# A change to a kernel

A Trainium2 kernel in raw Bass. Each change is traced through the code before it is run; then its result is given, and at the end why.

## The inputs

From the reference program:

~~~python
D_MODEL = 1024
BATCH = 1
SEQ = 256
DEPTH = 2
CONV_CH = D_MODEL // 2
CONV_WIDTH = 31
NSA_HEADS = 8
NSA_KV_HEADS = 2
HEAD_DIM = (D_MODEL // 2) // NSA_HEADS
CMP_BLOCK = 32
CMP_STRIDE = 16
CMP_HIDDEN = 256
SEL_BLOCK = 64
SEL_TOP_N = 16
WINDOW = 512
Q_BLOCK = 128
FORCE_SCORE = 1e4
SHORT_CONV_WIDTH = 3
MEM_LEN = 256
XA_HEADS = 4
XA_HEAD_DIM = D_MODEL // XA_HEADS
N_GROUPS = 4
EXPERTS_PER_GROUP = 8
N_EXPERTS = N_GROUPS * EXPERTS_PER_GROUP
EXPERT_HIDDEN = D_MODEL // 2
EXPERT_TOP_K = 2
DISPATCH_ROWS = 256
DN_ALPHA = (2 * DEPTH) ** 0.25
DN_BETA = (8 * DEPTH) ** -0.25
LN_EPS = 1e-5
NEG_INF = -1e30
KV_COLS = NSA_KV_HEADS * HEAD_DIM
EVEN_SPLIT_SIZES = (CONV_CH, CONV_CH, NSA_HEADS * HEAD_DIM, KV_COLS, KV_COLS, KV_COLS, KV_COLS, KV_COLS, KV_COLS, 3 * NSA_HEADS)
EVEN_IN_COLS = sum(EVEN_SPLIT_SIZES)
kernel_name = 'hybrid_conformer_nsa_shortconv_hmoe'
~~~

The reference program's inputs, by name, type and shape:

~~~text
x: float32 [1, 256, 1024]
mem: float32 [1, 256, 1024]
mem_wk: float32 [1024, 1024]
mem_wv: float32 [1024, 1024]
ev_w_in: float32 [1, 1024, 2328]
ev_conv_w: float32 [1, 31, 512]
ev_conv_b: float32 [1, 512]
ev_cnorm_g: float32 [1, 512]
ev_cnorm_b: float32 [1, 512]
ev_cmp_pe_k: float32 [1, 32, 64]
ev_cmp_w1_k: float32 [1, 2048, 256]
ev_cmp_w2_k: float32 [1, 256, 64]
ev_cmp_pe_v: float32 [1, 32, 64]
ev_cmp_w1_v: float32 [1, 2048, 256]
ev_cmp_w2_v: float32 [1, 256, 64]
ev_w_out: float32 [1, 1024, 1024]
od_w_in: float32 [1, 1024, 3072]
od_conv_w: float32 [1, 3, 1024]
od_w_out: float32 [1, 1024, 1024]
ln_mix_g: float32 [2, 1024]
ln_mix_b: float32 [2, 1024]
xa_wq: float32 [2, 1024, 1024]
xa_wo: float32 [2, 1024, 1024]
ln_xa_g: float32 [2, 1024]
ln_xa_b: float32 [2, 1024]
moe_wg: float32 [2, 1024, 4]
moe_bg: float32 [2, 4]
moe_we: float32 [2, 1024, 4, 8]
moe_be: float32 [2, 4, 8]
moe_w1: float32 [2, 32, 1024, 512]
moe_w3: float32 [2, 32, 1024, 512]
moe_w2: float32 [2, 32, 512, 1024]
ln_ffn_g: float32 [2, 1024]
ln_ffn_b: float32 [2, 1024]
~~~

## The kernel

This version passes the check below. Parts that the changes do not touch are left out, as marked.

~~~python
import math
from contextlib import ExitStack
import concourse.bass as bass
from concourse import mybir
F32 = mybir.dt.float32
BF16 = mybir.dt.bfloat16
U32 = mybir.dt.uint32
I32 = mybir.dt.int32
ACT = mybir.ActivationFunctionType
ALU = mybir.AluOpType
AX = mybir.AxisListType.X
P = 128
D = 1024
S = 256
TT = S // P
KC = D // P
DEPTH = 2
# ... lines 18 to 26 left out
NG = 4
EPG = 8
NE = NG * EPG
CAP = 32
Q = 4
# ... lines 32 to 39 left out
ALPHA = (2 * DEPTH) ** 0.25
# ... lines 41 to 46 left out
class Steps:
    def __init__(self, eng, sem):
        self.eng, self.sem, self.n = eng, sem, 0
    def mark(self, ins):
        ins.then_inc(self.sem, 1)
        self.n += 1
        return self.n
    def wait(self, n=None):
        self.eng.wait_ge(self.sem, self.n if n is None else n)
    def do(self, ins):
        self.mark(ins)
        self.wait()
def program(nc, T, out):
    ctx = ExitStack()
    with ctx:
        def sb(name, shape, dt=F32):
            return ctx.enter_context(nc.sbuf_tensor(name, shape, dt))
        def sem(name):
            return ctx.enter_context(nc.semaphore(name))
# ... lines 66 to 80 left out
        xT = sb("xT", [P, KC, S])
# ... lines 82 to 98 left out
        scr = sb("scr", [P, 2, S])
# ... lines 100 to 102 left out
        ones = sb("ones", [P, P])
# ... lines 104 to 110 left out
        half = sb("half", [P, TT])
        iota = sb("iota", [P, S + 1])
        eps = sb("eps", [P, 1])
        round_caps = sb("round_caps", [P, ROUNDS])
        u = sb("u", [P, S])
        rows1, rows2 = u[:, 0:P], u[0:C_ALL, P:2 * P]
        cw = sb("cw", [P, TAPS * CC])
        cols = sb("cols", [P, C_ALL])
# ... lines 119 to 124 stand in the diff
        topi = sb("topi", [P, TT, 2, 8], U32)
        topf = sb("topf", [P, TT, 2, 8])
        other = sb("other", [P, TT, NG])
        e01 = sb("e01", [P, TT, 2, NE])
        rs = sb("rs", [P, 8, TT])
        mask = sb("mask", [P, TT, NE])
        place = sb("place", [P, TT, NE])
        gate = sb("gate", [P, TT, NE])
        beyond = sb("beyond", [NE, ROUNDS])
        units_of = sb("units_of", [NE, 1])
        units = sb("units", [1, DEPTH, 2, NE + 1], I32)
        def carve(t, shapes):
            flat = t[:].rearrange({3: "p a b -> p (a b)", 4: "p a b c -> p (a b c)", 5: "p a b c d -> p (a b c d)"}[len(t.shape)])
            at, found = 0, []
            for names, sizes in shapes:
# ... lines 140 to 142 left out
                v_ = flat[:, at:at + n]
# ... lines 144 to 148 left out
        xgT, hid, hidT, th, glu, y, comb, disp, dispg = carve(xT, [
# ... lines 150 to 156 left out
        bn = sb("bn", [P, TT, Q, 6])
        mv = sb("mv", [P, TT, 2])
        rstd = sb("rstd", [P, TT, 1])
# ... lines 160 to 162 left out
        banks = [ctx.enter_context(nc.psum_tensor(f"bank{i}", [P, 512], F32)) for i in range(8)]
# ... lines 164 to 174 left out
        small_loaded = sem("small_loaded")
        bias_loaded = sem("bias_loaded")
# ... lines 177 to 182 left out
        dve_step = sem("dve_step")
# ... lines 184 to 203 left out
        ln_rstd = sem("ln_rstd")
        n_ready = sem("n_ready")
# ... lines 206 to 210 left out
        x_ready = [sem(f"x_ready{t}") for t in range(TT)]
        xT_by_dve = sem("xT_by_dve")
        xT_by_act = sem("xT_by_act")
        gexp_in = sem("gexp_in")
        gexp = sem("gexp")
        eexp_in = sem("eexp_in")
# ... lines 217 to 222 stand in the diff
        units_ready = sem("units_ready")
        class Family:
            def __init__(self, name):
                self.hid_done = sem(f"{name}_hid_done")
                self.tanh_done = sem(f"{name}_tanh_done")
# ... lines 228 to 239 left out
        families = [Family(f"moe{L}") for L in range(DEPTH)]
        slot_of, slot_uses, slot_last = {}, [0] * SLOTS, [None] * SLOTS
        order = []
        bank_of, fills, rotation = {}, [0] * 8, [0]
# ... lines 244 to 246 left out
        def slot(key):
            return slot_ap(slot_of[key][0])
        def wait_loaded(eng, key):
            s, n = slot_of[key]
            eng.wait_ge(loaded[s], 16 * n)
        def claim(pe, key, bank=None):
            b = rotation[0] if bank is None else bank
            if bank is None:
                rotation[0] = (b + 1) % 8
            if fills[b]:
                pe.wait_ge(bank_drained[b], fills[b])
            fills[b] += 1
            bank_of[key] = (b, fills[b])
            return banks[b]
        def filled(ins, key):
            ins.then_inc(bank_filled[bank_of[key][0]], 1)
        def wait_filled(eng, key):
            b, n = bank_of[key]
            eng.wait_ge(bank_filled[b], n)
            return banks[b]
        def drained(ins, key):
            ins.then_inc(bank_drained[bank_of[key][0]], 1)
        def wait_drained(eng, key):
            b, n = bank_of[key]
            eng.wait_ge(bank_drained[b], n)
# ... lines 272 to 278 left out
        def _(sp):
# ... lines 280 to 331 left out
            for L in range(DEPTH):
# ... lines 333 to 380 left out
                for e in range((TURNS - 2) * SETS, NE - SETS):
                    next_expert(e, e % SETS)
                for e in range(NE - SETS, NE):
# ... lines 384 to 387 left out
                at[0] = slots[(NE - SETS) % SETS][0]
            for t in range(TT):
                for done, h in enumerate((1, 0)):
                    hh = slice(512 * h, 512 * (h + 1))
# ... lines 392 to 395 left out
        def _(pe):
            mm = nc.tensor.matmul
            used = [0]
            def release(ins, key):
                assert order[used[0]] == key, (order[used[0]], key)
                used[0] += 1
                ins.then_inc(weights_used, 1)
            def keep_warm(ps, n):
# ... lines 404 to 415 stand in the diff
                    if h == 0:
                        keep_warm(ps, warm)
                        if key[0] == "n":
                            normal(key[1], t)
                    if key[0] == "x":
                        pe.wait_ge(x_loaded[t], 16)
                    for k in range(4):
                        cols_ = src[:, t, :].rearrange("p (q k) -> p k q", k=KC)[:, 4 * h + k, :]
                        ins = nc.tensor.transpose(ps[:, k * P:(k + 1) * P], cols_, ident[:, :])
                    filled(ins, (key, t, h))
            def transposed(key, src):
                for t in range(TT):
                    turned(key, src, t)
            AS_TURNED = [k for c in range(4) for k in (4 + c, c)]
            def fresh_part(i, k, t):
                c, h = k % 4, k // 4
                if c < 3:
                    pe.wait_ge((xT_by_act, xT_by_dve)[h], 3 * (TT * i + t) + c + 1)
                else:
                    wait_drained(pe, (("n", i), t, h))
            def wait_xT(key):
                for t in range(TT):
                    for h in range(2):
                        wait_drained(pe, (key, t, h))
            def by_weight(fresh, wkey, c0, rhs, ps, last):
                w = slot(wkey)[:, 0:KC * last].rearrange("p (k n) -> p k n", k=KC)
                for k in AS_TURNED:
                    if fresh is not None:
                        for t in range(TT):
# ... lines 445 to 451 stand in the diff
                    ws.append(slot(f"{name}{'ab'[h]}").rearrange("p (k n) -> p k n", k=KC))
                for t in range(TT):
                    for h in range(2):
                        ps = claim(pe, ("f", i, t, h))
                        for k in range(KC):
                            ins = mm(ps[:, :], oT[:, k, t * P:(t + 1) * P], ws[h][:, k, :], start=(k == 0), stop=(k == KC - 1))
# ... lines 458 to 463 stand in the diff
            def signal_release(key, tile):
                b, n = bank_of[tile]
                pe.wait_ge(bank_filled[b], n)
                release(pe.nop(), key)
            pe.wait_ge(zero_ready, 1)
# ... lines 469 to 471 left out
            for c in range(CC):
                ps = claim(pe, ("a", c))
                if c == 0:
                    keep_warm(ps, 4)
# ... lines 476 to 478 left out
                by_weight(None, "av", c * P, xT, ps[:, 0:S], 512)
            wait_loaded(pe, "ag")
            for c in range(CC):
                filled(by_weight(None, "ag", c * P, xT, banks[bank_of[("a", c)][0]][:, S:2 * S], 512), ("a", c))
# ... lines 483 to 485 left out
            ps = claim(pe, ("cols",))
            nc.tensor.transpose(ps[:, 0:TAPS * CC], rows1[0:TAPS * CC, :], ident[0:TAPS * CC, 0:TAPS * CC])
            filled(nc.tensor.transpose(ps[:, 128:128 + C_ALL], rows2[0:C_ALL, :], ident[0:C_ALL, 0:C_ALL]), ("cols",))
# ... lines 489 to 624 left out
            pe.wait_ge(small_loaded, 16 * 12)
# ... lines 626 to 641 left out
            for r in range(2):
                ps = claim(pe, ("sc", r))
                rr = slice(r * HD, (r + 1) * HD)
                for t in range(TT):
                    for c in range(CC):
                        ins = mm(ps[:, (t * CC + c) * 16:(t * CC + c) * 16 + NCMP], qT[rr, c, t * P:(t + 1) * P],
                                 k_cmpT[rr, c // 2, 0:NCMP], start=True, stop=True)
                filled(ins, ("sc", r))
# ... lines 650 to 654 left out
            signal_release("mv1", ("mv", 1, 1))
# ... lines 656 to 661 left out
                if c > 0:
                    weigh(c - 1)
                attend(c)
            weigh(CC - 1)
            rotation[0] = 0
# ... lines 667 to 672 stand in the diff
                        for part in "chb":
                            wait_loaded(pe, f"od_{part}{h}")
                        for c in range(4):
                            ps = claim(pe, ("odc", 4 * h + c))
                            by_weight(2 if h == 0 and c == 0 else None, f"od_c{h}", c * P, xT, ps[:, 0:S], 512)
                            filled(by_weight(None, f"od_h{h}", c * P, xT, ps[:, S:2 * S], 512), ("odc", 4 * h + c))
                            ps = claim(pe, ("odb", 4 * h + c))
                            filled(by_weight(None, f"od_b{h}", c * P, xT, ps[:, 0:S], 512), ("odb", 4 * h + c))
                        signal_release(f"od_c{h}", ("odb", 4 * h + 3))
                        release(pe.nop(), f"od_h{h}")
# ... lines 683 to 689 stand in the diff
                    if j % 2 == 0:
                        wait_loaded(pe, wkey)
                    ps = claim(pe, ("xq", L, j))
                    for c in range(2):
                        ins = by_weight(3 * L if j + c == 0 else None, wkey, ((2 * j + c) % 4) * P, xT, ps[:, c * S:(c + 1) * S], 512)
                    filled(ins, ("xq", L, j))
                    if j % 2:
                        signal_release(wkey, ("xq", L, j))
                def xscores(h):
                    wait_drained(pe, ("xq", L, h))
                    ps = claim(pe, ("xs", L, h))
                    for t in range(TT):
                        for c in range(2):
                            ins = mm(ps[:, t * S:(t + 1) * S], qxT[:, 2 * h + c, t * P:(t + 1) * P],
                                     mem_kT[:, 2 * h + c, :], start=(c == 0), stop=(c == 1))
                    filled(ins, ("xs", L, h))
                def xattend(h):
                    pe.wait_ge(prob_ready, 2 * CC + L * XH + h + 1)
                    ps = claim(pe, ("xp", L, h))
# ... lines 709 to 712 left out
                    filled(ins, ("xp", L, h))
                def xweigh(h):
                    wait_drained(pe, ("xp", L, h))
                    ps = claim(pe, ("xo", L, h))
                    for c in range(2):
                        for m in range(2):
                            ins = mm(ps[:, c * S:(c + 1) * S], mem_v[:, m, (2 * h + c) * P:(2 * h + c + 1) * P],
                                     probT[:, h % 2, 0, m, :], start=(m == 0), stop=(m == 1))
                    filled(ins, ("xo", L, h))
                xqueries(0)
                xqueries(1)
                if L == 0:
                    for j in range(4):
                        wait_drained(pe, ("mk", j))
                        wait_drained(pe, ("mv", j % 2, j // 2))
# ... lines 728 to 740 left out
                xweigh(1)
                xattend(3)
                xweigh(2)
                xweigh(3)
                for h in range(XH):
# ... lines 746 to 761 stand in the diff
                    mm(acc[q][:, t * n:(t + 1) * n], residual[:, :], x[:, t, q * n:(q + 1) * n],
                       start=False, stop=False, skip_group_check=True)
                for q in range(Q):
                    mm(acc[q][:, :], zero16[:, 0:P], zero16[:, :], start=True, stop=False, skip_group_check=True)
                pe.wait_ge(x_ready[0], 3 * L + 2)
# ... lines 767 to 769 left out
                ps = claim(pe, ("pos", L))
                pe.wait_ge(bank_drained[7], fills[7])
                pe.wait_ge(mask_ready, TT * (L + 1))
                mm(ps[:, 0:NE], tri[:, :], mask[:, 0, :], start=True, stop=True)
                mm(ps[:, NE:2 * NE], tri[:, :], mask[:, 1, :], start=True, stop=False)
                filled(mm(ps[:, NE:2 * NE], ones[:, :], mask[:, 0, :], start=False, stop=True), ("pos", L))
                bX, b1, _, bY = banks[4:8]
                for t in range(TT):
                    ins = mm(bY[0:NE, 0:ROUNDS], mask[:, t, :], ones[:, 0:ROUNDS], start=(t == 0), stop=(t == TT - 1))
                ins.then_inc(counted, 1)
                pe.wait_ge(x_ready[1], 3 * L + 2)
# ... lines 781 to 785 left out
                qs = [slice(q * CAP, (q + 1) * CAP) for q in range(Q)]
# ... lines 787 to 825 left out
                mm(bY[0:1, 64 + NE:64 + 2 * NE], units_of[:, :], tri[0:NE, 0:NE], start=True, stop=True).then_inc(first_ready, 1)
# ... lines 827 to 874 left out
                for q in range(Q):
                    filled(mm(acc[q][:, 0:8], zero16[:, 0:P], zero16[:, 0:8], start=False, stop=True, skip_group_check=True),
                           ("f", 3 * L + 2, q))
                if L + 1 < DEPTH:
                    turned(("n", 3 * L + 2), x, 0, 14)
                    turned(("n", 3 * L + 2), x, 1, 4)
        def gain(st, v, i, t):
            v.wait_ge(gb_loaded, 32 * (i + 1))
            for h in range(2):
                wait_filled(v, (("n", i), t, h))
            return st.mark(nc.vector.tensor_tensor(x[:, t, :], x[:, t, :], gb[:, 0, :], ALU.mult))
        def gain_bias(st, v, i, t, multiplied=None):
            st.wait(gain(st, v, i, t) if multiplied is None else multiplied)
            nc.vector.tensor_tensor(x[:, t, :], x[:, t, :], gb[:, 1, :], ALU.add).then_inc(x_ready[t], 1)
        def row_rstd(v, i, t, groups):
            nc.vector.bn_aggr(out=mv[:, t, :], in_=bn[:, t, 0:groups, :].rearrange("p a b -> p (a b)")).then_inc(ln_stats, 1)
        def to_xT(st, v, i, t):
            ps = wait_filled(v, (("n", i), t, 1))
            for k in range(4, KC):
                ins = nc.vector.tensor_scalar(xT[:, k, t * P:(t + 1) * P], ps[:, (k - 4) * P:(k - 3) * P],
                                              lngT[:, i, 0, k:k + 1], lngT[:, i, 1, k:k + 1], ALU.mult, ALU.add)
# ... lines 896 to 938 stand in the diff
            return 2 * Q if i == LAST else Q + Q // 2
        def moe_norm_dve(st, v, i):
            L, n = i // 3, D // Q
            def stats(t, qs):
                for q in qs:
                    ps = wait_filled(v, ("f", i, q))
                    nc.vector.bn_stats(out=bn[:, t, q, :], in_=ps[:, t * n:(t + 1) * n]).then_inc(bank_stats, 1)
            def moments(t):
                v.wait_ge(bank_stats, 2 * Q * L + Q * (t + 1))
                row_rstd(v, i, t, Q)
            def shifts(t):
                v.wait_ge(ln_rstd, 2 * i + t + 1)
                nc.vector.scalar_tensor_tensor(out=shift[:, t, :], in0=mv[:, t, 0:1], scalar=-1.0, in1=rstd[:, t, :],
                                               op0=ALU.mult, op1=ALU.mult).then_inc(row_scale[t], 1)
            stats(0, range(Q))
            moments(0)
            stats(1, MOE_ORDER[:2])
            shifts(0)
            stats(1, MOE_ORDER[2:])
            moments(1)
            if i < LAST:
# ... lines 960 to 962 left out
                for q in range(2):
                    ps = banks[bank_of[("f", i, q)][0]]
# ... lines 965 to 967 left out
                    v.sem_inc(bank_drained[bank_of[("f", i, q)][0]], 1)
# ... lines 969 to 972 left out
            else:
                v.wait_ge(gb_loaded, 32 * (i + 1))
                for t in range(TT):
                    for done, h in enumerate((1, 0)):
                        hh = slice(512 * h, 512 * (h + 1))
                        v.wait_ge(act_plain[t], (Q, Q // 2)[t] * L + 2 * (done + 1))
                        st.do(nc.vector.tensor_tensor(x[:, t, hh], x[:, t, hh], gb[:, 0, hh], ALU.mult))
                        nc.vector.tensor_tensor(x[:, t, hh], x[:, t, hh], gb[:, 1, hh], ALU.add).then_inc(out_ready, 1)
                        if t + done == 0:
                            shifts(1)
        def moe_norm_act(a, i):
            L, n = i // 3, D // Q
            for t in range(TT):
                a.wait_ge(row_scale[t], L + 1)
                for done, q in enumerate(MOE_ORDER):
                    if t == 1 and i < LAST and q < 2:
                        continue
# ... lines 990 to 992 left out
                    ins = nc.scalar.activation(x[:, t, q * n:(q + 1) * n], ps[:, t * n:(t + 1) * n], ACT.Identity,
                                               scale=rstd[:, t, :], bias=shift[:, t, :])
                    ins.then_inc(act_plain[t], 1)
            if i < LAST:
                a.wait_ge(act_plain[1], Q // 2 * (L + 1))
                for q in (2, 3):
                    a.sem_inc(bank_drained[bank_of[("f", i, q)][0]], 1)
# ... lines 1000 to 1005 stand in the diff
                    if k < 3:
                        ins.then_inc(xT_by_act, 1)
                drained(ins, (("n", i), t, 0))
        @block.vector
        def _(v):
            st = Steps(v, dve_step)
            tt, ts, stt, cp = nc.vector.tensor_tensor, nc.vector.tensor_scalar, nc.vector.scalar_tensor_tensor, nc.vector.tensor_copy
# ... lines 1013 to 1015 left out
            nc.vector.memset(g8[:, :, :], NEG)
            st.do(nc.vector.memset(pc[:, :, :, :], 0.0))
            zeros_set = st.n
            for t in range(TT):
                for h in range(2):
                    if h:
                        ps = wait_filled(v, (("x",), t, h))
                        drained(cp(xT[:, 4 * h:4 * h + 4, t * P:(t + 1) * P], ps[:, :].rearrange("p (k s) -> p k s", k=4)), (("x",), t, h))
            for c in range(CC):
                v.wait_ge(sig_ready, c + 1)
                ps = banks[bank_of[("a", c)][0]]
                drained(stt(out=aT[:, c, PAD:PAD + S], in0=scr[:, c % 2, :], scalar=1.0, in1=ps[:, 0:S], op0=ALU.add, op1=ALU.mult), ("a", c))
            ps = wait_filled(v, ("cols",))
            ts(cw[:, 0:TAPS * CC], ps[:, 0:TAPS * CC], 0.5, None, ALU.mult)
            drained(cp(cols[:, :], ps[:, P:P + C_ALL]), ("cols",))
            wait_drained(v, ("cols",))
            for t in range(TT):
                ps = wait_filled(v, (("mem",), t, 1))
                drained(cp(memT[:, 4:8, t * P:(t + 1) * P], ps[:, :].rearrange("p (k s) -> p k s", k=4)), (("mem",), t, 1))
# ... lines 1035 to 1044 left out
            for k in range(TAPS):
                for c in range(CC):
# ... lines 1047 to 1051 left out
                    st.wait(base + (k - 1) * CC + c + 1)
# ... lines 1053 to 1067 left out
            drained(ins, ("cmean",))
            wait_drained(v, ("cmean",))
            for c in range(CC):
                tt(aT[:, c, PAD:PAD + S], oT[:, c, :], oT[:, c, :], ALU.mult).then_inc(sq_ready, 1)
# ... lines 1072 to 1075 left out
            st.wait()
            for c in range(CC):
                ts(oT[:, c, :], oT[:, c, :], cols[:, C_CG + c:C_CG + c + 1], cols[:, C_CN + c:C_CN + c + 1],
                   ALU.mult, ALU.add).then_inc(convn_ready, 1)
# ... lines 1080 to 1082 left out
            st.wait()
            for c in range(CC):
                ts(oT[:, c, :], oT[:, c, :], 0.5, None, ALU.mult).then_inc(a_out, 1)
# ... lines 1086 to 1091 left out
            drained(tt(gt, gt, hh, ALU.mult), ("ch",))
            v.wait_ge(gelu_tanh, 1)
            stt(out=hh, in0=gt, scalar=1.0, in1=hh, op0=ALU.add, op1=ALU.mult).then_inc(gelu_out, 1)
# ... lines 1095 to 1097 left out
            st.wait(zeros_set)
            v.wait_ge(consts_ready, 2)
            gv = gates[:, :, :].rearrange("p t (h b) -> p t h b", b=3)
            for r in range(2):
# ... lines 1102 to 1108 left out
                drained(ins, ("sc", r))
# ... lines 1110 to 1130 left out
            def soft_in(c):
                o = 32 + 16 * (c % 2)
                ps = wait_filled(v, ("s", c, 0))
                nc.vector.tensor_reduce(stat[:, o:o + 4], ps[:, :].rearrange("p (n k) -> p n k", n=4), AX, ALU.max, negate=True).then_inc(neg_max, 1)
                for r in range(2):
                    ps = wait_filled(v, ("s", c, 1 + r))
                    nc.vector.tensor_reduce(stat[:, o + 8 + 2 * r:o + 10 + 2 * r], ps[:, :].rearrange("p (b k) -> p b k", b=2),
                                            AX, ALU.max, negate=True).then_inc(neg_max, 1)
            def soft_out(c, t):
# ... lines 1140 to 1149 left out
                st.do(tt(s2, s2, gv[:, t, 2 * c:2 * c + 2, 1:3], ALU.mult))
                pv = weights[c % 2][:, :, t, 0:2 * n].rearrange("p r (b k) -> p r b k", b=2)
                tt(pv, pv, s2.unsqueeze(3).to_broadcast([P, 2, 2, n]), ALU.mult).then_inc(prob_ready, 1)
            def evac_pU(c):
                ps = wait_filled(v, ("pT", c, 2))
                drained(cp(probT[:, 0, :, :, P:S], ps[:, :].rearrange("p (b k q) -> p b k q", b=2, k=2)), ("pT", c, 2))
            soft_in(0)
            for c in range(CC):
                soft_out(c, 0)
                soft_out(c, 1)
# ... lines 1160 to 1165 stand in the diff
                    for c in range(KC):
                        pch = wait_filled(v, ("odc", c))
                        v.wait_ge(od_c, c + 1)
                        ub = aT[:, c % 2, PAD - 2:PAD + S]
                        st.do(tt(aT[:, c % 2, PAD:PAD + S], scr[:, c % 2, :], pch[:, S:2 * S], ALU.mult))
                        w = [cols[:, C_OD + 8 * k + c:C_OD + 8 * k + c + 1] for k in range(3)]
                        drained(ts(u[:, :], ub[:, 2:2 + S], w[2], None, ALU.mult), ("odc", c))
                        wait_drained(v, ("odc", c))
                        for k in (1, 0):
# ... lines 1175 to 1181 stand in the diff
                    nc.vector.tensor_reduce(stat[:, o:o + 2], ps[:, :].rearrange("p (t k) -> p t k", t=2), AX, ALU.max, negate=True).then_inc(neg_max, 1)
                def x_out(h):
                    o = 32 + 8 * (h % 2)
                    wait_drained(v, ("xs", L, h))
                    s2 = stat[:, o + 2:o + 4]
                    st.do(nc.vector.reciprocal(s2, s2))
                    pv = prob[:, h % 2, :, 0:S]
                    tt(pv, pv, s2.unsqueeze(2).to_broadcast([P, 2, S]), ALU.mult).then_inc(prob_ready, 1)
                x_in(0)
                for h in range(XH):
                    x_out(h)
                    if h + 1 < XH:
                        x_in(h + 1)
                    ps = wait_filled(v, ("xp", L, h))
# ... lines 1196 to 1213 stand in the diff
                    st.do(nc.vector.max(top[:, t, 1, :], every))
                    st.do(nc.vector.max_index(topi[:, t, 1, :], top[:, t, 1, :], every))
                def two_experts(t):
                    st.do(cp(topf[:, t, 1, 0:2], topi[:, t, 1, 0:2]))
# ... lines 1218 to 1234 stand in the diff
                def column(t_, e):
                    return t_[:, :, bass.ds(e, 1)] if not isinstance(e, int) else t_[:, :, e:e + 1]
                def build(e, r):
                    at_ = slice(1, 1 + CAP) if isinstance(r, int) else bass.ds(r * CAP + 1, CAP)
                    tt(disp, iota[:, at_].unsqueeze(1).to_broadcast([P, TT, CAP]),
                       column(place, e).to_broadcast([P, TT, CAP]), ALU.is_equal).then_inc(fam.disp_built, 1)
                def weight(e):
                    tt(dispg, disp.unsqueeze(2).to_broadcast([P, TT, Q, CAP]),
                       column(gate, e).unsqueeze(3).to_broadcast([P, TT, Q, CAP]), ALU.mult).then_inc(fam.disp_gated, 1)
                def take(fam, xg):
                    nc.vector.transpose(xg, banks[4][:, 0:S].rearrange("p (q k) -> p k q", k=KC)).then_inc(fam.gathered, 1)
                def silu_in(fam):
                    stt(out=glu, in0=th, scalar=1.0, in1=banks[5][0:P // 2, 0:S], op0=ALU.add, op1=ALU.mult).then_inc(fam.glu_done, 1)
                def glu_out(fam):
                    for a in range(2):
                        ins = stt(out=hid[a * 64:(a + 1) * 64, :], in0=glu[:, a * P:(a + 1) * P], scalar=0.5,
                                  in1=banks[5][P // 2:P, a * P:(a + 1) * P], op0=ALU.mult, op1=ALU.mult)
# ... lines 1252 to 1264 left out
                drained(stt(out=place[:, :, :], in0=pv, scalar=1.0, in1=mask[:, :, :], op0=ALU.add, op1=ALU.mult), ("pos", L))
# ... lines 1266 to 1269 left out
                nc.vector.tensor_reduce(units_of[:, :], beyond[:, :], AX, ALU.add).then_inc(units_of_ready, 1)
# ... lines 1271 to 1276 left out
                cp(units[0:1, L, :, 0:NE], banks[7][0:1, 64:64 + 2 * NE].rearrange("p (f e) -> p f e", f=2)).then_inc(units_ready, 1)
# ... lines 1278 to 1285 left out
                st.wait()
# ... lines 1287 to 1308 left out
                v.sem_inc(fam.disp_built, 1)
# ... lines 1310 to 1313 left out
        def _(a):
            st = Steps(a, act_step)
            act, cp = nc.scalar.activation, nc.scalar.copy
            for t in range(TT):
                ps = wait_filled(a, (("x",), t, 0))
                drained(cp(xT[:, 0:4, t * P:(t + 1) * P], ps[:, :].rearrange("p (k s) -> p k s", k=4)), (("x",), t, 0))
            for c in range(CC):
# ... lines 1321 to 1323 left out
                act(scr[:, c % 2, :], ps[:, S:2 * S], ACT.Tanh, scale=0.5).then_inc(sig_ready, 1)
            for t in range(TT):
                ps = wait_filled(a, (("mem",), t, 0))
                drained(cp(memT[:, 0:4, t * P:(t + 1) * P], ps[:, :].rearrange("p (k s) -> p k s", k=4)), (("mem",), t, 0))
# ... lines 1328 to 1330 left out
            for j in range(2):
                ps = wait_filled(a, ("q", j))
                drained(nc.scalar.mul(qT[:, 2 * j:2 * j + 2, :], ps[:, :].rearrange("p (c s) -> p c s", c=2), HD ** -0.5), ("q", j))
# ... lines 1334 to 1341 left out
            a.sem_inc(bank_drained[bank_of[("z",)][0]], 1)
# ... lines 1343 to 1345 left out
            drained(ins, ("k",))
            for t in range(TT):
# ... lines 1348 to 1350 left out
                drained(ins, ("v", t))
            for j in range(4):
                ps = wait_filled(a, ("mk", j))
                drained(nc.scalar.mul(mem_kT[:, 2 * j:2 * j + 2, :], ps[:, :].rearrange("p (c s) -> p c s", c=2), (D // XH) ** -0.5), ("mk", j))
            ps = wait_filled(a, ("cvar",))
            drained(act(scr[:, 0, :], ps[:, 0:S], ACT.Sqrt, bias=eps[:, :]), ("cvar",))
# ... lines 1357 to 1361 left out
            def exps(c):
# ... lines 1363 to 1377 left out
                drained(ins, ("s", c, 0))
                for r in range(2):
# ... lines 1380 to 1385 left out
                    drained(ins, ("s", c, 1 + r))
            def evac_pT(c):
                for r in range(2):
                    ps = wait_filled(a, ("pT", c, r))
                    st.mark(cp(probT[:, r, :, 0, 0:P], ps[:, 0:2 * P].rearrange("p (b q) -> p b q", b=2)))
                    drained(cp(pcT[:, r, :], ps[0:16, 2 * P:4 * P]), ("pT", c, r))
                ps = wait_filled(a, ("pT", c, 3))
                drained(cp(probT[:, 1, :, :, P:S], ps[:, :].rearrange("p (b k q) -> p b k q", b=2, k=2)), ("pT", c, 3))
            def evac_mv(t, h):
                ps = wait_filled(a, ("mv", t, h))
                drained(cp(mem_v[:, t, h * 512:(h + 1) * 512], ps[:, :]), ("mv", t, h))
            evac_mv(0, 0)
            ps = wait_filled(a, ("chT",))
            drained(cp(ghidT[:, :, :], ps[:, 0:P].rearrange("p (c n) -> p c n", c=2)), ("chT",))
# ... lines 1400 to 1402 left out
            drained(nc.scalar.mul(v_cmp[0:NCMP, :, :], ps[0:NCMP, 64:64 + 2 * HD].rearrange("p (g n) -> p g n", g=2), 0.5), ("c2",))
# ... lines 1404 to 1408 left out
            for c in range(CC):
                if c + 1 < CC:
                    exps(c + 1)
                if c > 0:
                    ps = wait_filled(a, ("o", c - 1))
                    drained(cp(oT[:, CC + c - 1, :], ps[:, 0:S]), ("o", c - 1))
                evac_pT(c)
            ps = wait_filled(a, ("o", CC - 1))
            drained(cp(oT[:, 2 * CC - 1, :], ps[:, 0:S]), ("o", CC - 1))
            for L in range(DEPTH):
                if L == 1:
                    for c in range(KC):
# ... lines 1421 to 1423 left out
                        cp(scr[:, c % 2, :], ps[:, 0:S]).then_inc(od_c, 1)
                if L == 0:
                    a.wait_ge(small_loaded, 16 * 12)
                norm_act(a, 3 * L)
                def evac_xq(j):
                    ps = wait_filled(a, ("xq", L, j))
                    drained(cp(qxT[:, 2 * j:2 * j + 2, :], ps[:, :].rearrange("p (c s) -> p c s", c=2)), ("xq", L, j))
                def xexps(h):
# ... lines 1432 to 1437 left out
                    drained(act(prob[:, h % 2, 1, 0:S], ps[:, S:2 * S], ACT.Exp, bias=stat[:, o + 1:o + 2], accum_out=stat[:, o + 3:o + 4]), ("xs", L, h))
                def evac_xo(h):
                    ps = wait_filled(a, ("xo", L, h))
                    drained(cp(oT[:, 2 * h:2 * h + 2, :], ps[:, :].rearrange("p (c s) -> p c s", c=2)), ("xo", L, h))
# ... lines 1442 to 1461 left out
                def first_half(fam, n1):
                    a.wait_ge(fam.hid_done, n1)
                    act(th, banks[5][0:P // 2, 0:S], ACT.Tanh, scale=0.5).then_inc(fam.tanh_done, 1)
                def second_half(fam, n1, cb, yy):
                    a.wait_ge(fam.comb_done, n1)
                    cp(cb, banks[7][:, S:2 * S]).then_inc(fam.comb_ready, 1)
                    a.wait_ge(fam.y_done, n1)
                    cp(yy, banks[7][:, 0:D // Q]).then_inc(fam.y_ready, 1)
# ... lines 1470 to 1486 left out
        def _(g):
# ... lines 1488 to 1495 left out
            def small(dst, src):
                g.dma_start(dst, src).then_inc(small_loaded, 16)
# ... lines 1498 to 1502 left out
            for m in range(2):
                for s, n in enumerate(("ln_mix", "ln_xa", "ln_ffn")):
                    dst = lngT[:, :, m, :].rearrange("p (l s) k -> p s l k", s=3)[:, s, :, :]
                    g.dma_start(dst, T[f"{n}_{'gb'[m]}"].rearrange("l (p k) -> p l k", k=KC)).then_inc(small_loaded, 16)
            g.dma_start(rbias[:, :, 0:NG], T["moe_bg"].unsqueeze(0).to_broadcast([P, DEPTH, NG])).then_inc(bias_loaded, 16)
            g.dma_start(rbias[:, :, NG:NG + NE], T["moe_be"].rearrange("l g e -> l (g e)").unsqueeze(0).to_broadcast([P, DEPTH, NE])).then_inc(bias_loaded, 16)
# ... lines 1509 to 1525 left out
            def load_gb(i):
                n = ("ln_mix", "ln_xa", "ln_ffn")[i % 3]
                for m in range(2):
                    g.dma_start(gb[:, m, :], T[f"{n}_{'gb'[m]}"][i // 3:i // 3 + 1, :].to_broadcast([P, D])).then_inc(gb_loaded, 16)
            def norm(i):
                for t in range(TT):
                    g.wait_ge(ln_stats, 2 * i + t + 1)
                    st.do(nc.gpsimd.tensor_scalar(vare[:, t, :], mv[:, t, 1:2], EPS, None, ALU.add))
                    nc.gpsimd.tensor_tensor(rstd[:, t, :], vare[:, t, :], half[:, t:t + 1], ALU.pow).then_inc(ln_rstd, 1)
# ... lines 1535 to 1546 left out
            for i in range(LN_COUNT):
# ... lines 1548 to 1550 left out
                if i + 1 < LN_COUNT:
                    for t in range(TT):
                        g.wait_ge(x_ready[t], i + 1)
# ... lines 1554 to 1571 left out
~~~

## The check

Each version is built for the chip and then run in the instruction-level simulator with its race detector on. The run must end, and the outputs must be finite and agree with the reference within bounds. A version can fail by a data race, a semaphore race, a deadlock, NaN or inf, wrong values, a read of memory that it has not written, or a refusal by the build. The simulator fills memory that was never written with NaN and refuses most reads of bytes that still belong to an earlier tile. The race detector takes semaphore waits and drains, with what follows from them, as order. Queue order serves between TensorE's matmuls and transposes, except in the row-tile case below; on another engine it does not order a compute instruction's write after an earlier compute instruction's read, whatever the distance. It also counts as data races, when nothing orders them, two engines on one PSUM bank and 32-partition quadrant, reads included; two matmuls from different row tiles of one tiling mode into one bank and quadrant; and two Pool instructions in which different Q7 cores both read or both write the same 16 partitions, the cores being counted from each operand's start partition. A wait on an engine's compute instruction covers its earlier compute instructions. Most reads of SBUF or PSUM bytes last written under another tensor's name are refused, padding included.

## Change 1, to the kernel above

~~~diff
--- before.py
+++ after.py
@@ -119,6 +119,7 @@
         lngT = sb("lngT", [P, LN_COUNT, 2, KC])
         wr = sb("wr", [P, DEPTH, KC, NG + NE])
         rbias = sb("rbias", [P, DEPTH, NG + NE])
+        wr_sum = sb("wr_sum", [P, DEPTH, NG + NE])
         lg = sb("lg", [P, TT, NG, EPG])
         g8 = sb("g8", [P, TT, 8])
         top = sb("top", [P, TT, 2, 8])
@@ -217,6 +218,7 @@
         eexp = sem("eexp")
         mask_ready = sem("mask_ready")
         xa_done = sem("xa_done")
+        wr_folded = sem("wr_folded")
         counted = sem("counted")
         units_of_ready = sem("units_of_ready")
         first_ready = sem("first_ready")
@@ -404,12 +406,15 @@
                 for _ in range(n):
                     mm(ps[:, :], zero16[:, 0:P], zero16[:, :], start=True, stop=True)
             def normal(i, t):
-                if i % 3 == 2:
+                if i % 3 == 1:
+                    for h in range(2):
+                        wait_drained(pe, ("f", i, t, h))
+                elif i % 3 == 2:
                     pe.wait_ge(act_plain[t], sum((Q, Q // 2)[t] for j in range(2, i + 1, 3)))
                     if t == 1:
                         pe.wait_ge(dve_plain, Q // 2 * (i // 3 + 1))
                 else:
-                    pe.wait_ge(n_ready, 2 * (2 * (i // 3) + i % 3) + t + 1)
+                    pe.wait_ge(n_ready, 4 * (i // 3) + t + 1)
             def turned(key, src, t, warm=0):
                 for h in range(2):
                     ps = claim(pe, (key, t, h))
@@ -445,7 +450,7 @@
                             fresh_part(fresh, k, t)
                     ins = mm(ps, w[:, k, c0:c0 + P], rhs[:, k, :], start=(k == 4), stop=(k == 3))
                 return ins
-            def out_projection(name, i):
+            def out_projection(name, i, between=None):
                 ws = []
                 for h in range(2):
                     wait_loaded(pe, f"{name}{'ab'[h]}")
@@ -458,6 +463,8 @@
                         filled(ins, ("f", i, t, h))
                         if t == 1 and h == 0:
                             turned(("n", i), x, 0)
+                            if between is not None:
+                                between()
                     if t == 1:
                         signal_release(f"{name}a", ("f", i, 1, 0))
                         signal_release(f"{name}b", ("f", i, 1, 1))
@@ -667,6 +674,11 @@
             pe.wait_ge(a_out, CC)
             for c in range(CC):
                 wait_drained(pe, ("o", c))
+            def fold_router():
+                ps = claim(pe, ("fold",))
+                pe.wait_ge(wr_folded, 1)
+                n = 2 * DEPTH * (NG + NE)
+                filled(mm(ps[:, 0:n], ones[:, :], scr[:, :, :].rearrange("p a s -> p (a s)")[:, S:S + n], start=True, stop=True), ("fold",))
             for L in range(DEPTH):
                 if L == 1:
                     for h in range(2):
@@ -683,7 +695,7 @@
                         release(pe.nop(), f"od_b{h}")
                     for c in range(KC):
                         wait_drained(pe, ("odb", c))
-                out_projection(f"wo_mix{L}", 3 * L)
+                out_projection(f"wo_mix{L}", 3 * L, fold_router if L == 0 else None)
                 turned(("n", 3 * L), x, 1, 10)
                 def xqueries(j):
                     wkey = f"xq{L}{j // 2}"
@@ -746,16 +758,23 @@
                     wait_drained(pe, ("xo", L, h))
                 pe.nop().then_inc(xa_done, 1)
                 out_projection(f"xo{L}", 3 * L + 1)
-                def logits(t, warm=0):
-                    ps = claim(pe, ("lg", L, t))
-                    keep_warm(ps, warm)
-                    for k in AS_TURNED:
-                        fresh_part(3 * L + 1, k, t)
-                        ins = mm(ps[:, 0:NG + NE], xT[:, k, t * P:(t + 1) * P], wr[:, L, k, :], start=(k == 4), stop=(k == 3))
-                    filled(ins, ("lg", L, t))
-                logits(0)
-                turned(("n", 3 * L + 1), x, 1, 7)
-                logits(1, 6)
+                def logits(t, part):
+                    if part == 0:
+                        claim(pe, ("lg", L, t))
+                        for h in range(2):
+                            wait_drained(pe, (("n", 3 * L + 1), t, h))
+                    ps = banks[bank_of[("lg", L, t)][0]]
+                    for k in range(4 * part, 4 * part + 4):
+                        ins = mm(ps[:, 0:NG + NE], xT[:, k, t * P:(t + 1) * P], wr[:, L, k, :], start=(k == 0), stop=(k == KC - 1))
+                    if part == 1:
+                        filled(ins, ("lg", L, t))
+                if L == 0:
+                    wait_drained(pe, ("fold",))
+                logits(0, 0)
+                turned(("n", 3 * L + 1), x, 1)
+                logits(0, 1)
+                logits(1, 0)
+                logits(1, 1)
                 acc = [claim(pe, ("f", 3 * L + 2, q), bank=q) for q in range(Q)]
                 def start_sum(q, t):
                     n = D // Q
@@ -896,43 +915,43 @@
                 if k < KC - 1:
                     ins.then_inc(xT_by_dve, 1)
             drained(ins, (("n", i), t, 1))
-        def norm_dve(st, v, i, between=None, behind=None):
+        def norm_stats(st, v, i, t, h):
+            if i and h == 0:
+                v.wait_ge(x_ready[t], i)
+            key = ("f", i, t, h)
+            ps = wait_filled(v, key)
+            xx = x[:, t, h * 512:(h + 1) * 512]
+            drained(nc.vector.scalar_tensor_tensor(out=xx, in0=xx, scalar=ALPHA, in1=ps[:, :], op0=ALU.mult, op1=ALU.add), key)
+            wait_drained(v, key)
+            st.mark(nc.vector.bn_stats(out=bn[:, t, h, :], in_=xx))
+        def norm_dve(st, v, i, behind=None):
             if i == 0:
                 v.wait_ge(small_loaded, 16 * 12)
-            def stats(t, h):
-                if i and h == 0:
-                    v.wait_ge(x_ready[t], i)
-                key = ("f", i, t, h)
-                ps = wait_filled(v, key)
-                xx = x[:, t, h * 512:(h + 1) * 512]
-                drained(nc.vector.scalar_tensor_tensor(out=xx, in0=xx, scalar=ALPHA, in1=ps[:, :], op0=ALU.mult, op1=ALU.add), key)
-                wait_drained(v, key)
-                st.mark(nc.vector.bn_stats(out=bn[:, t, h, :], in_=xx))
             def plain(t):
                 st.wait()
                 row_rstd(v, i, t, 2)
                 v.wait_ge(ln_rstd, 2 * i + t + 1)
                 nc.vector.tensor_scalar(x[:, t, :], x[:, t, :], mv[:, t, 0:1], rstd[:, t, :], ALU.subtract, ALU.mult).then_inc(n_ready, 1)
-            stats(0, 0)
-            stats(0, 1)
+            norm_stats(st, v, i, 0, 0)
+            norm_stats(st, v, i, 0, 1)
             plain(0)
-            stats(1, 0)
+            norm_stats(st, v, i, 1, 0)
             to_xT(st, v, i, 0)
             gain_bias(st, v, i, 0)
-            stats(1, 1)
-            if between is None:
-                plain(1)
-                to_xT(st, v, i, 1)
-            else:
-                st.wait()
-                row_rstd(v, i, 1, 2)
-                between()
-                v.wait_ge(ln_rstd, 2 * i + 2)
-                nc.vector.tensor_scalar(x[:, 1, :], x[:, 1, :], mv[:, 1, 0:1], rstd[:, 1, :], ALU.subtract, ALU.mult).then_inc(n_ready, 1)
+            if behind is not None:
                 behind()
-                to_xT(st, v, i, 1)
-                return
+            norm_stats(st, v, i, 1, 1)
+            plain(1)
+            to_xT(st, v, i, 1)
             gain_bias(st, v, i, 1)
+        def raw_to_xT(v, i, t):
+            ps = wait_filled(v, (("n", i), t, 1))
+            drained(nc.vector.tensor_copy(xT[:, 4:KC, t * P:(t + 1) * P], ps[:, :].rearrange("p (k s) -> p k s", k=4)), (("n", i), t, 1))
+        def row_plain(st, v, i, t):
+            v.wait_ge(ln_rstd, 2 * i + t + 1)
+            for h in range(2):
+                wait_filled(v, (("n", i), t, h))
+            return st.mark(nc.vector.tensor_scalar(x[:, t, :], x[:, t, :], mv[:, t, 0:1], rstd[:, t, :], ALU.subtract, ALU.mult))
         MOE_ORDER = (2, 3, 0, 1)
         LAST = LN_COUNT - 1
         def moe_plain_by_act(i):
@@ -1000,6 +1019,9 @@
         def norm_act(a, i):
             for t in range(TT):
                 ps = wait_filled(a, (("n", i), t, 0))
+                if i % 3 == 1:
+                    drained(nc.scalar.copy(xT[:, 0:4, t * P:(t + 1) * P], ps[:, :].rearrange("p (k s) -> p k s", k=4)), (("n", i), t, 0))
+                    continue
                 for k in range(4):
                     ins = nc.scalar.activation(xT[:, k, t * P:(t + 1) * P], ps[:, k * P:(k + 1) * P], ACT.Identity,
                                                scale=lngT[:, i, 0, k:k + 1], bias=lngT[:, i, 1, k:k + 1])
@@ -1160,6 +1182,36 @@
                 if c + 1 < CC:
                     soft_in(c + 1)
                 evac_pU(c)
+            NR = NG + NE
+            def fold_router():
+                v.wait_ge(small_loaded, 16 * 12)
+                flat = scr[:, :, :].rearrange("p a s -> p (a s)")
+                for L in range(DEPTH):
+                    for m in (1, 0):
+                        w = wr[:, L, :, :] if m == 0 else flat[:, 0:KC * NR // 2].rearrange("p (k n) -> p k n", n=NR)
+                        sums = flat[:, S + (2 * L + m) * NR:S + (2 * L + m + 1) * NR]
+                        for half in range(2):
+                            ks = slice(4 * half, 4 * half + 4)
+                            dst = w[:, ks, :] if m == 0 else w
+                            st.do(tt(dst, wr[:, L, ks, :], lngT[:, 3 * L + 1, m, ks].unsqueeze(2).to_broadcast([P, 4, NR]), ALU.mult))
+                            if half == 0 or m == 0:
+                                pass
+                            if m == 1:
+                                part = sums if half == 0 else e01[:, :, :, :].rearrange("p t m e -> p (t m e)")[:, 0:NR]
+                                st.do(nc.vector.tensor_reduce(part, w.rearrange("p k n -> p n k"), AX, ALU.add))
+                                if half == 1:
+                                    st.do(tt(sums, sums, part, ALU.add))
+                            elif half == 1:
+                                st.do(nc.vector.tensor_reduce(sums, w.rearrange("p k n -> p n k"), AX, ALU.add))
+                st.wait()
+                v.sem_inc(wr_folded, 1)
+            def take_fold():
+                ps = wait_filled(v, ("fold",))
+                v.wait_ge(bias_loaded, 32)
+                for L in range(DEPTH):
+                    ts(wr_sum[:, L, :], ps[:, 2 * L * NR:(2 * L + 1) * NR], -1.0, None, ALU.mult)
+                    ins = tt(rbias[:, L, :], rbias[:, L, :], ps[:, (2 * L + 1) * NR:(2 * L + 2) * NR], ALU.add)
+                drained(ins, ("fold",))
             for L in range(DEPTH):
                 if L == 1:
                     st.do(nc.vector.memset(aT[:, 0:2, PAD - 2:PAD], 0.0))
@@ -1175,7 +1227,9 @@
                             st.do(stt(out=u[:, :], in0=ub[:, k:k + S], scalar=w[k], in1=u[:, :], op0=ALU.mult, op1=ALU.add))
                         ps = wait_filled(v, ("odb", c))
                         drained(tt(oT[:, c, :], u[:, :], ps[:, 0:S], ALU.mult), ("odb", c))
-                norm_dve(st, v, 3 * L)
+                if L == 0:
+                    fold_router()
+                norm_dve(st, v, 3 * L, take_fold if L == 0 else None)
                 def x_in(h):
                     ps = wait_filled(v, ("xs", L, h))
                     o = 32 + 8 * (h % 2)
@@ -1196,18 +1250,24 @@
                     drained(cp(probT[:, h % 2, 0, :, :], ps[:, :].rearrange("p (m s) -> p m s", m=2)), ("xp", L, h))
                 fam = families[L]
                 def group_logits(t):
-                    if t == 0:
-                        v.wait_ge(bias_loaded, 32)
+                    i = 3 * L + 1
+                    v.wait_ge(ln_rstd, 2 * i + t + 1)
                     ps = wait_filled(v, ("lg", L, t))
-                    st.do(tt(g8[:, t, 0:NG], ps[:, 0:NG], rbias[:, L, 0:NG], ALU.add))
-                    drained(tt(lg[:, t, :, :], ps[:, NG:NG + NE].rearrange("p (g e) -> p g e", g=NG),
-                               rbias[:, L, NG:NG + NE].rearrange("p (g e) -> p g e", g=NG), ALU.add), ("lg", L, t))
+                    every = lg[:, t, :, :].rearrange("p g e -> p (g e)")
+                    groups = g8[:, t, 0:NG]
+                    for dst, c0, c1 in ((groups, 0, NG), (every, NG, NG + NE)):
+                        ins = stt(out=dst, in0=wr_sum[:, L, c0:c1], scalar=mv[:, t, 0:1], in1=ps[:, c0:c1], op0=ALU.mult, op1=ALU.add)
+                        if c0 == 0:
+                            st.mark(ins)
+                    drained(ins, ("lg", L, t))
+                    st.do(stt(out=groups, in0=groups, scalar=rstd[:, t, :], in1=rbias[:, L, 0:NG], op0=ALU.mult, op1=ALU.add))
                     st.do(nc.vector.max(top[:, t, 0, :], g8[:, t, :]))
-                    st.do(nc.vector.max_index(topi[:, t, 0, :], top[:, t, 0, :], g8[:, t, :]))
+                    st.mark(nc.vector.max_index(topi[:, t, 0, :], top[:, t, 0, :], g8[:, t, :]))
+                    wait_drained(v, ("lg", L, t))
+                    st.do(stt(out=every, in0=every, scalar=rstd[:, t, :], in1=rbias[:, L, NG:NG + NE], op0=ALU.mult, op1=ALU.add))
                 def one_group(t):
                     st.do(cp(topf[:, t, 0, 0:1], topi[:, t, 0, 0:1]))
                     st.do(ts(other[:, t, :], iota[:, 0:NG], topf[:, t, 0, 0:1], NEG, ALU.not_equal, ALU.mult))
-                    wait_drained(v, ("lg", L, t))
                     st.do(tt(lg[:, t, :, :], lg[:, t, :, :], other[:, t, :].unsqueeze(2).to_broadcast([P, NG, EPG]), ALU.add))
                 def two_best(t):
                     every = lg[:, t, :, :].rearrange("p g e -> p (g e)")
@@ -1218,17 +1278,29 @@
                     st.do(tt(e01[:, t, :, :], iota[:, 0:NE].unsqueeze(1).to_broadcast([P, 2, NE]),
                              topf[:, t, 1, 0:2].unsqueeze(2).to_broadcast([P, 2, NE]), ALU.is_equal))
                     tt(mask[:, t, :], e01[:, t, 0, :], e01[:, t, 1, :], ALU.add).then_inc(mask_ready, 1)
-                def first_tile():
-                    one_group(0)
-                    two_best(0)
-                norm_dve(st, v, 3 * L + 1, lambda: group_logits(0), first_tile)
-                two_experts(0)
-                multiplied = gain(st, v, 3 * L + 1, 1)
-                group_logits(1)
-                one_group(1)
-                two_best(1)
-                two_experts(1)
-                gain_bias(st, v, 3 * L + 1, 1, multiplied)
+                def route(t):
+                    group_logits(t)
+                    one_group(t)
+                    two_best(t)
+                    two_experts(t)
+                i = 3 * L + 1
+                norm_stats(st, v, i, 0, 0)
+                norm_stats(st, v, i, 0, 1)
+                st.wait()
+                row_rstd(v, i, 0, 2)
+                norm_stats(st, v, i, 1, 0)
+                raw_to_xT(v, i, 0)
+                st.wait(row_plain(st, v, i, 0))
+                gain_bias(st, v, i, 0)
+                norm_stats(st, v, i, 1, 1)
+                st.wait()
+                row_rstd(v, i, 1, 2)
+                raw_to_xT(v, i, 1)
+                plain_made = row_plain(st, v, i, 1)
+                route(0)
+                route(1)
+                st.wait(plain_made)
+                gain_bias(st, v, i, 1)
                 def exponents():
                     ts(rs[:, 0, :], top[:, :, 0, 0], -1.0, None, ALU.mult).then_inc(gexp_in, 1)
                     tt(rs[:, 2, :], top[:, :, 1, 1], top[:, :, 1, 0], ALU.subtract).then_inc(eexp_in, 1)
~~~

### Trace

1. The diff, hunk by hunk.
 - It adds SBUF `wr_sum` [P, 2, 36] and semaphore `wr_folded`.
 - `normal`: for `i % 3 == 1` it waits for the `("f", i, t, h)` drains, otherwise for `n_ready` at `4 * (i // 3) + t + 1`.
 - `out_projection` gains a `between` callback. PE `fold_router` does one ones-matmul over `scr` columns 256:400 into a claimed bank.
 - `logits` is split in two parts around `turned(..., 1)`, waiting on whole-bank drains.
 - DVE gets `norm_stats`, a rewritten `norm_dve`, `raw_to_xT` and `row_plain`. `norm_act` gets one raw copy and `continue` for `i % 3 == 1`.
 - DVE `fold_router` and `take_fold` use `scr`, `e01`, `wr`, `wr_sum` and `rbias`.
 - `group_logits` applies mean and rstd after the matmul. The xa norm is written out with `route`.

2. Are the fold's extents legal? NR = 36. The product temporary takes `flat[:, 0:144]`, and the sums take four blocks of 36 from column 256, ending at 400 of 512. `part` takes 36 of `e01`'s 128 columns. The matmul output has 144 fp32 columns, inside the bank's 512. `wr_sum` costs 288 bytes per partition. The extents close.

3. Are the fold's values right? For m=1 the bias product reads unscaled `wr`, half by half, and the halves are added. For m=0 `wr` is scaled in place, then reduced over all eight k. Every step is `st.do`. The ones-matmul sums over partitions and broadcasts. `take_fold` negates block 2L and adds block 2L+1 to `rbias`. Then rstd·(x·W' − mean·sum W') + rbias' is the intended affine norm followed by the router.

4. Does the fold wait in a circle? DVE runs `fold_router` before `norm_dve(0)`. PE claims the fold bank after `turned(("n", 0), x, 0)` and waits for `wr_folded` 1. DVE reaches `take_fold` after tile 0 and before `norm_stats(...,1,1)`. PE fills `("fold",)` before `("f",0,1,1)`. The orders agree, and PE waits for the fold drain before the first logits.

5. Can x be overwritten while PE transposes its raw form? `norm_stats` drains `("f", i, t, h)` after writing x, and PE waits for both drains. `row_plain` does `wait_filled(v, (("n", i), t, h))` for both h before its write. DVE's own bn_stats reads are covered by `st.wait()`. This closes the removed `n_ready` order for i=1.

6. Does splitting the logits group break accumulation? k=0 has start and k=7 has stop. The transposes between the halves go to separately claimed banks. The Trainium skill's PSUM page confines a `first_mm` clear to its own 2 KiB bank, so the partial sum survives. Part 0 waits for both `(("n",1),0,h)` drains, one by ACT and one by DVE, covering all eight k.

7. Is `group_logits` ordered on DVE? The first stt writes `groups` and is only marked. The second writes `every`. The third, inside `st.do(stt(out=groups, in0=groups, ...))`, is issued before any wait on the first. That is a read after write with one instruction between. The Trainium skill's VectorE page says a same-engine read after write needs a semaphore in general, but that one intervening DVE op removed the stale read. There is no write after an earlier read of `groups` here. The check text names that hazard as unordered at any distance and does not settle this one. It remains a possible race report.

8. Which increments did the rewritten xa norm lose? `plain` gave `n_ready` +1 per tile, and the old `norm_dve` also ran for i=1. Now only i=0 and i=3 reach `plain`, while `row_plain` marks `dve_step` and `gain_bias` increments `x_ready`. After layer 0 `n_ready` is 2, where it was 4. For i=3 PE waits for 4·1+0+1 = 5 at tile 0, but `plain(0)` brings it only to 3. DVE then stands in `to_xT(...,3,0)`, whose bank PE has not filled.

9. Do the xT counters suffer too? `fresh_part` is unchanged and waits for `3 * (TT * i + t) + c + 1` on `xT_by_act` or `xT_by_dve`. `norm_act` used to add 3 per tile for every i; the new `continue` skips both tiles of i=1. `raw_to_xT` adds nothing to `xT_by_dve`, where `to_xT` added 3.
 - i=0, t=0, c=0 waits for 1: met. i=0, t=1, c=2 waits for 6: met.
 - i=1 adds 0, and the counts stay at 6.
 - i=2: `by_weight(2 if h == 0 and c == 0 else None, ...)` starts at k=4, t=0, so it waits for `xT_by_dve` ≥ 3·4+0+1 = 13. The whole of norm 2 can bring it only to 6+6 = 12.
 The old total before i=2 was 12, so the first increment made 13. Some moe norm lines are left out, but they are untouched, and the old thresholds fit exactly 3 per tile.

10. Can anything release that wait? It is the first layer 1 projection on PE. DVE waits for `("odc", 0)`, ACT for the same bank, and neither can produce another xT increment before it. The wait is permanent on every schedule, earlier than the `n_ready` shortage of step 8.

11. Ranking. The starved `xT_by_dve` wait at 13 against a ceiling of 12 is certain, with the `n_ready` wait of 5 behind it. The unwaited read of `groups` comes earlier in the run but depends on how an intervening instruction is judged. The forecast is a hang at the start of layer 1, with a data race report on `g8` as the alternative.

Verdict before the run: it deadlocks (chance of passing: 2 in 100).

### Result

The version failed with a data race.

~~~text
RaceCondition: Single-core race (core 0)
READ(g8) without proper synchronization with prior op WRITE(g8) which is DVE instruction #310, but this READ is only synchronized with DVE instructions through #307.
Prior Instruction I-4296 : DVE TensorScalarPtr wait:S[bank_filled7]>=12 out=[dt.float32@g8_set:[[16, 128], [1, 4]]] in=[dt.float32@wr_sum_set:[[72, 128], [1, 4]], dt.float32@mv_set:[[4, 128], [1, 1]], dt.float32@bank7_set:[[512, 128], [1, 4]]] op0=AluOpType.mult reverse0=False op1=AluOpType.add reverse1=False apply_transpose=False is_tensor_scalar_addr=False is_scalar_tensor_tensor=True is_tensor_tensor_scan=False negate_second_output=False  update:S[dve_step]++1
Current Instruction I-4298 : DVE TensorScalarPtr out=[dt.float32@g8_set:[[16, 128], [1, 4]]] in=[dt.float32@g8_set:[[16, 128], [1, 4]], dt.float32@rstd_set:[[2, 128], [1, 1]], dt.float32@rbias_set:[[72, 128], [1, 4]]] op0=AluOpType.mult reverse0=False op1=AluOpType.add reverse1=False apply_transpose=False is_tensor_scalar_addr=False is_scalar_tensor_tensor=True is_tensor_tensor_scan=False negate_second_output=False  update:S[dve_step]++1
~~~

## Trying a fix

Step 7 found it: write I-4296 into `g8` is DVE instruction #310, and read I-4298 is synchronized only through #307. A wait on that mark is missing. Steps 8 and 9 hold too: thresholds 5 and 13 must drop the increments that norms 1 and 4 no longer make.

~~~diff
--- before.py
+++ after.py
@@ -415,5 +415,5 @@
                         pe.wait_ge(dve_plain, Q // 2 * (i // 3 + 1))
                 else:
-                    pe.wait_ge(n_ready, 4 * (i // 3) + t + 1)
+                    pe.wait_ge(n_ready, 2 * (i // 3) + t + 1)
             def turned(key, src, t, warm=0):
                 for h in range(2):
@@ -436,5 +436,5 @@
                 c, h = k % 4, k // 4
                 if c < 3:
-                    pe.wait_ge((xT_by_act, xT_by_dve)[h], 3 * (TT * i + t) + c + 1)
+                    pe.wait_ge((xT_by_act, xT_by_dve)[h], 3 * (TT * (i - (i + 1) // 3) + t) + c + 1)
                 else:
                     wait_drained(pe, (("n", i), t, h))
@@ -1261,4 +1261,5 @@
                             st.mark(ins)
                     drained(ins, ("lg", L, t))
+                    st.wait()
                     st.do(stt(out=groups, in0=groups, scalar=rstd[:, t, :], in1=rbias[:, L, 0:NG], op0=ALU.mult, op1=ALU.add))
                     st.do(nc.vector.max(top[:, t, 0, :], g8[:, t, :]))
~~~

`st.wait()` orders the first write of `groups` before its in-place read. At i=2 the xT waits now start at 7 over a base of 6, at i=3 at 13 over 12; `n_ready` asks for 3 at i=3, which `plain(0)` gives. The extra wait needs no other engine. The risk is a left-out line that waits on these counters with old totals, or a layer 1 fault still hidden; passing is likely. Chance of passing: 82 in 100.

The patched version passed the check.

The run confirms that the three edits together pass the check; it was made in the simulator, not on a chip. The patch cures the fault: `st.wait()` stands before the in-place update of `groups` and after the write of `every` is issued, so it gives up no part of the change. The `n_ready` and `fresh_part` edits were not run alone, so the shortages they mend rest on the count, which for norm 2 takes three increments per tile partly from left-out lines. The try names norms 1 and 4, but only norm 1 comes before the waits for 5 and 13, so only its increments are missing there.

## Why change 1 failed

The deciding rule is in the check's text: waits and drains, with what follows from them, make order, and queue order serves between TensorE's matmuls and transposes, except in the row-tile case, but not between these two VectorE instructions. `st.do` waits after its instruction, not before, and `drained(...)` increments a semaphore and waits for nothing, so neither protects the read.

Before the change the write was `st.do(tt(g8[:, t, 0:NG], ...))`, which waited at once.

Harm on a chip is unclear. The Trainium skill's VectorE page says the DRAIN does not make a same-engine read-after-write safe, and that the vendor's compiler treats it as needing a semaphore. It also measured that one intervening DVE op removed the stale read, and one such op stands here. This pair was not run on a chip.

The trace in hindsight. Step 7 found the exact pair, then went wrong with "does not settle this one". The check's text takes "semaphore waits and drains" as order and exempts only TensorE queue order. The sentence about a write after an earlier read narrows nothing for a read after a write. The step let the skill page's measurement of an intervening op stand in for the checker's rule.

Step 11 then ranked a certain report as possible. It also said itself that the read "comes earlier in the run": `route(0)` of layer 0 precedes layer 1's projection. Only the rule was misapplied.

Step 1 also misreads `normal`: "otherwise for `n_ready`" holds only for `i % 3 == 0`, since the kept `elif i % 3 == 2` branch waits for `act_plain` and, at t=1, `dve_plain`. The later steps do not rest on this.

Steps 8 and 9 still hold by count. That hang was not run, since the race stopped the failing version first, and the patched version lowers both thresholds.

To carry over. When a Vector result that was waited for at once is split into a marked write and a later in-place use, check that a wait from which that write's completion follows, such as one on that mark or on a later Vector instruction, or a drain, stands before the reader, since an intervening Vector op does not count as order for this checker. Rank such a pair by its place in the run, ahead of a later certain hang.
